# A change to a kernel

A Trainium2 kernel in raw Bass. Each change is traced through the code before it is run; then its result is given, and at the end why.

## The inputs

From the reference program:

~~~python
D_MODEL = 1024
BATCH = 1
SEQ = 256
DEPTH = 2
ATTN_HEADS = 8
ATTN_HEAD_DIM = 64
ATTN_WIDTH = ATTN_HEADS * ATTN_HEAD_DIM
IDX_HEADS = 4
IDX_HEAD_DIM = 64
MAX_TOPK = 256
Q_BLOCK = 128
HGRN_HEADS = 4
HGRN_KEY_DIM = 128
HGRN_VAL_DIM = 128
HGRN_F_WIDTH = HGRN_HEADS * HGRN_KEY_DIM
HGRN_WIDTH = HGRN_HEADS * HGRN_VAL_DIM
HGRN_CHUNK = 64
D_FF = -(-8 * D_MODEL // (3 * 256)) * 256
ROPE_THETA = 10000.0
EPS = 1e-6
IN_WIDTHS = (ATTN_WIDTH, ATTN_WIDTH, ATTN_WIDTH,
             IDX_HEADS * IDX_HEAD_DIM, IDX_HEAD_DIM, IDX_HEADS,
             HGRN_F_WIDTH, HGRN_F_WIDTH, HGRN_WIDTH, HGRN_WIDTH,
             D_MODEL, D_MODEL)
D_IN = sum(IN_WIDTHS)
DEPTH_2 = 1
D_MIX = D_MODEL
ATTN_WIDTH_2 = D_MIX // 2
HEAD_DIM = 64
N_HEADS = ATTN_WIDTH_2 // HEAD_DIM
CONV_WIDTH = D_MIX - ATTN_WIDTH_2
CONV_GROUPS = CONV_WIDTH // HEAD_DIM
CONV_K = 31
D_IN_2 = 3 * ATTN_WIDTH_2 + N_HEADS + 2 * CONV_WIDTH
D_FF_2 = int(math.ceil((8 * D_MODEL / 3) / 256) * 256)
def setup_inputs(seed=0):
    out = dict(first_inputs(seed))
    for name, value in second_inputs(seed + 1).items():
        if name != "x":
            out[name + "_2"] = value
    return out
def setup_inputs(seed=0):
    import zlib
    import numpy as np
    out = dict(_drawn_inputs(seed))
    spreads = {}
    factors = {'norm_mix': 4.07,
     'norm_ffn': 4.4,
     'q_norm': 8.0,
     'k_norm': 8.0,
     'hgrn_norm': 8.0,
     'hgrn_lower_bound': 6.234,
     'conv_b_2': 64.0,
     'conv_ln_g_2': 37.312,
     'conv_ln_b_2': 200.0,
     'mix_pre_g_2': 13.019,
     'mix_post_g_2': 34.224,
     'ffn_pre_g_2': 27.312,
     'ffn_post_g_2': 36.6,
     'ada_b_2': 4.0}
    for name, (base, spread) in spreads.items():
        noise = np.random.default_rng([zlib.crc32(name.encode()), seed]).standard_normal(out[name].shape)
        drawn = base * np.exp(spread * noise) if base else spread * noise
        out[name] = __import__('jax').numpy.asarray(drawn.astype(out[name].dtype))
    for name, factor in factors.items():
        out[name] = (out[name] * factor).astype(out[name].dtype)
    return out
~~~

## The kernel

This version passes the check below. Parts that the changes do not touch are left out, as marked.

~~~python
import math
from contextlib import ExitStack
import numpy as np
import concourse.bass as bass
from concourse import mybir
F32 = mybir.dt.float32
F32R = mybir.dt.float32r
I32 = mybir.dt.int32
U8 = mybir.dt.uint8
ALU = mybir.AluOpType
ACT = mybir.ActivationFunctionType
AX = mybir.AxisListType.X
P = 128
D = 1024
T = 256
NT = T // P
KC = D // P
DH = 64
# ... lines 19 to 23 left out
FF = 2816
FS = FF // 256
CONV_K = 31
SCALE = DH ** -0.5
# ... lines 28 to 32 left out
RAW = 6
SPL = 3
UC = 256
# ... lines 36 to 47 left out
PADW = T + CONV_K - 1
# ... lines 49 to 60 left out
        for name, w, kind, n in (("aq", W_AQ, "tw", 2), ("ak", W_AK, "tw", 2), ("av", W_AV, "tw", 2),
                                 ("hf", W_HF, "fm", 2), ("hq", W_HQ, "fm", 2), ("hg", W_HG, "fm", 2),
                                 ("ga", W_GA, "fm", 2), ("hi", W_HI, "tw", 2)):
# ... lines 64 to 69 left out
    for name, w, kind in (("gate0", V_GATE, "fm"), ("val0", V_VAL, "fm"), ("f", V_F, "fm"),
                          ("q0", V_Q, "fm"), ("q1", V_Q + UC, "fm"), ("k0", V_K, "fm"), ("k1", V_K + UC, "fm"),
                          ("v0", V_V, "tm"), ("v1", V_V + UC, "tm"),
                          ("gate1", V_GATE + UC, "fm"), ("val1", V_VAL + UC, "fm")):
# ... lines 74 to 77 left out
UNITS = plan_units()
# ... lines 79 to 85 left out
def dmas_of(m):
    return 2 if UNITS[m][0] == "merge" else 1
LANDED = []
for _m in range(len(UNITS)):
# ... lines 90 to 102 stand in the diff
    count, bank, last, out = {"act": 0, "dve": 0, "gu": 0}, 0, {}, []
    for u in UNITS:
        e = evac_engine(u)
        banks, free = [], []
        if e:
            count[e] += 1
        if u[0] == "tw" and e:
            banks = out[-1][0]
# ... lines 111 to 117 stand in the diff
                bank = (bank + 1) % 4
            for x in banks if e else []:
                last[x] = (e, count[e])
        out.append((banks, free, count[e] if e else 0))
    return out
BANKS = plan_banks()
def build(nc, a, out):
    base = (nc.sbuf_base + 31) // 32 * 32
    def at(name, shape, dt, off_kb):
        return nc.alloc_sbuf_tensor_at(name, shape, dt, offset=base + int(off_kb * 1024))[:]
# ... lines 128 to 130 left out
    xT = at("xT", [P, KC, T], F32, 96)
    hh = at("h_hi", [P, KC, T], F32R, 104)
    hl = at("h_lo", [P, KC, T], F32R, 112)
    hn = at("h_norm", [P, KC, T], F32, 120)
    rel = at("rel", [P, IH, T], F32, 120)
    ytm = at("y_tm", [P, NT, 512], F32, 120)
    scr = at("scratch", [P, RH, T], F32, 124)
# ... lines 138 to 143 stand in the diff
    hk = at("hgrn_k", [P, RH, T], F32, 132)
    qT = at("qT", [P, 4, T], F32, 136)
# ... lines 146 to 163 left out
    AT = at("AT", [P, RH, 3, P], F32, 167)
# ... lines 165 to 179 left out
    sg = [at(f"silu_g{i}", [P, 512], F32, 183 + 2 * i) for i in range(2)]
    gu = at("gu", [P, 512], F32, 187)
    gu_h = [at(f"gu_hi{i}", [P, 2, T], F32R, 189 + 2 * i) for i in range(2)]
# ... lines 183 to 197 stand in the diff
        top[0] += (int(np.prod(shape[1:])) * (1 if dt == U8 else 4) + 31) // 32 * 32
        return t
# ... lines 200 to 203 left out
    ones = small("ones", [P, P])
# ... lines 205 to 214 left out
    den = small("row_sum", [P, NT, H])
    cact = small("c_act", [P, KC])
# ... lines 217 to 222 stand in the diff
    inv = con[:, CCOLS["inv"][0]:CCOLS["inv"][0] + 32]
    eps = con[:, CCOLS["eps"][0]:CCOLS["eps"][0] + 1]
    def pc(name, i=0, n=1):
        o = COLS[name][0] + i
        return par[:, o:o + n]
    S = [nc.alloc_psum_tensor(f"stream{i}", [P, 512], F32)[:] for i in range(4)]
    A = [nc.alloc_psum_tensor(f"steps{i}", [P, 512], F32)[:] for i in range(4)]
    sem = nc.alloc_semaphore
    class Event:
        def __init__(self, name, n=1):
            self.sem, self.n, self.seen = sem(name), n, 0
        def at(self, b, i=0):
            return self.sem, b * self.n + i + 1
        def upto(self, b):
            return self.sem, (b + 1) * self.n
# ... lines 238 to 240 left out
        def step(self):
            self.count += 1
            self.last = (self.sem, self.count)
            return self.sem, 1
        def mark(self, event):
            event.seen += 1
            self.last = (event.sem, event.seen)
            return event.sem, 1
# ... lines 249 to 259 left out
    n_sq, n_ms, n_rs, n_hn, n_hi, n_lo = (Event(n, k) for n, k in (
        ("norm_squares", 4), ("norm_sum", 1), ("norm_rstd", 1), ("norm_out", 4), ("norm_hi", 4), ("norm_lo", 4)))
    n_fold, p_fold = Event("norm_squares_folded", 4), Event("post_squares_folded", 4)
    p_sq, p_ms, p_rs = Event("post_squares", 4), Event("post_sum"), Event("post_rstd")
    x_hi, x_lo, n_rt, rt_set = Event("x_gained_hi", 4), Event("x_gained_lo", 4), Event("rstd_turned"), Event("rstd_of_token_set")
    sg_silu, d_part = Event("gate_silu_set", 2), Event("down_part", 3)
    x_new = Event("x_updated", 4)
    y_copied = Event("y2_copied", 4)
    x2_new = Event("x2_updated", 4)
    ada_out = Event("ada_evacuated")
# ... lines 270 to 275 stand in the diff
    qk_sq, qk_ss, qk_rs, qk_rot, qk_t, qkT_set = (Event(n, k) for n, k in (
        ("qk_squares", 2), ("qk_sums", 2), ("qk_rstd", 2), ("qk_rotated", 2), ("qk_transposed", 4), ("qkT_set", 4)))
    a_lg, a_mx, a_ex, a_pt, a_pte, a_pv, a_y, a_yt, a_hi, a_lo = (Event(n, k) for n, k in (
# ... lines 279 to 281 left out
        Event(n, k) for n, k in (
            ("keys_set", 1), ("decayed", 16),
            ("pair_products", 18), ("recurrence_out", 2), ("o_squares", 2), ("o_sum", 2), ("o_rstd", 2),
            ("yh_set", 1), ("yh_hi_set", 1), ("yh_lo_set", 1), ("pairs_taken", 10), ("blocks_copied", 6)))
# ... lines 286 to 288 left out
    f_gu, f_hi, f_lo = Event("gu_set", FS), Event("gu_hi_set", FS), Event("gu_lo_set", FS)
    evac["gu"] = f_gu.sem
    c_diag, c_tap, c_pe = Event("diagonals_set", 4), Event("last_chunk_summed"), Event("last_chunk_set")
    c_f, c_cum, c_conv, c_ms, c_mu, c_cen, c_sq, c_var, c_rs, c_aff, c_act, c_hi, c_lo = (
        Event(n, k) for n, k in (
            ("f_parts", 1), ("cum_set", 1), ("conv_set", 1), ("conv_sum", 1), ("conv_mean", 1),
            ("conv_centred", 1), ("conv_squares", 1), ("conv_var", 1), ("conv_rstd", 1), ("conv_affine", 4),
            ("conv_silu", 4), ("conv_hi_set", 4), ("conv_lo_set", 4)))
# ... lines 297 to 303 left out
        return 2048 if UNITS[m][0] in ("down", "merge") else (4 if UNITS[m][0] == "tw" else KC) * ncols(m)
    def bank(m, i=0):
        return S[BANKS[m][0][i]]
    def evacuated(m):
        return evac[evac_engine(UNITS[m])], BANKS[m][2]
# ... lines 309 to 333 left out
        slot, done = raw[m % RAW], landed[m % RAW]
        if m >= RAW:
            sp.wait_ge(*lo_at(m - RAW))
        kind, b, name, c, w = UNITS[m]
# ... lines 338 to 355 left out
    def _(sp):
# ... lines 357 to 366 left out
        for j in range(4):
            sp.wait_ge(*x2_new.at(1, j))
            sp.dma_start(out.rearrange("(c p) t -> p c t", p=P)[:, 2 * j:2 * j + 2, :],
                         xT[:, 2 * j:2 * j + 2, :]).then_inc(out_done, 16)
        sp.wait_ge(out_done, 64)
    @block.tensor
    def _(pe):
        cur = [0]
        def three(dst, w_h, w_l, x_h, x_l, start, stop):
# ... lines 376 to 382 stand in the diff
                kind, b, name, _, _ = UNITS[m]
                w = ncols(m)
                n_k = {"down": 2, "tw": 4}.get(kind, KC)
                hi = wh[m % SPL][:, 0:held(m)]
                lo = wl[m % SPL][:, 0:held(m)]
                hi = hi.rearrange("p (k n) -> p k n", k=n_k)
                lo = lo.rearrange("p (k n) -> p k n", k=n_k)
                pe.wait_ge(*lo_at(m))
                for e, c in BANKS[m][1]:
                    pe.wait_ge(evac[e], c)
                if m in ada_unit:
# ... lines 394 to 400 stand in the diff
                if kind == "tm":
                    for t in range(NT):
                        ts = slice(P * t, P * t + P)
                        for k in range(KC):
                            ready(k)
                            dst = bank(m)[:, UC * t:UC * t + w]
# ... lines 407 to 409 left out
                elif kind == "tw":
                    k0 = 0 if first_half(UNITS[m]) else 4
                    for t in range(NT):
                        ts = slice(P * t, P * t + P)
                        for k in range(4):
                            ready(k0 + k)
                            dst = bank(m, t)[:, 0:w]
# ... lines 417 to 419 left out
                elif kind == "merge":
                    for half, (x_h, x_l) in enumerate(((ya_h, ya_l), (yh_h, yh_l))):
                        ready(4 * half)
                        for n in range(2):
                            for k in range(4):
                                ws = (slice(None), 4 * half + k, slice(P * n, P * n + P))
                                mm = three(bank(m, half)[:, T * n:T * n + T], hi[ws], lo[ws], x_h[:, k, :],
                                           x_l[:, k, :], k == 0, k == 3)
                elif kind == "down":
# ... lines 429 to 431 left out
                    for n in range(KC):
                        for k in range(2):
                            ws = (slice(None), k, slice(P * n, P * n + P))
# ... lines 435 to 437 left out
                        if name == FS - 1 and n in (1, 3, 5):
                            mm.then_inc(d_part.sem, 1)
                else:
                    for n in range(w // P):
                        for k in range(KC):
                            ready(k)
                            ws = (slice(None), k, slice(P * n, P * n + P))
# ... lines 445 to 452 stand in the diff
                pe.wait_ge(evac[e], c)
            pe.wait_ge(ada_summed, ADA_LAYER * (b + 1))
            for j in range(2 * ADA_LAYER):
                mm = pe.matmul(S[ada_bank[b]][:, j:j + 1], ada_sum[:, j // 2, P * (j % 2):P * (j % 2) + P], ones[:, 0:1],
                               start=True, stop=True)
            mm.then_inc(ada_done, 1)
        def norm_sum(ni):
            for j in range(4):
# ... lines 461 to 467 stand in the diff
            mm.then_inc(p_ms.sem, 1)
        def normed(ni, pairs=range(4)):
            return {2 * j: [n_lo.at(ni, j)] for j in pairs}
        def gained(ni, pairs=range(4)):
            return {2 * j: [x_lo.at(ni, j)] for j in pairs}
# ... lines 473 to 479 left out
        def attend(b, qt, free):
            n_s = P * (qt + 1)
            qs = slice(P * qt, P * qt + P)
            B = A
# ... lines 484 to 531 left out
        def out_block(m, k, n, x_h, x_l, kk):
            ws = (slice(None), k, slice(P * n, P * n + P))
            hi = wh[m % SPL].rearrange("p (k n) -> p k n", k=KC)
            lo = wl[m % SPL].rearrange("p (k n) -> p k n", k=KC)
            return three(bank(m)[:, T * n:T * n + T], hi[ws], lo[ws], x_h[:, kk, :], x_l[:, kk, :], k == 0 and n == 0,
                         k == KC - 1)
        def first_outs():
# ... lines 539 to 548 left out
            for i in range(SPL):
# ... lines 550 to 553 left out
                        mm = out_block(m + i, 4 + k, n, yc_h, yc_l, k)
# ... lines 555 to 561 stand in the diff
            stream(1)
            pe.wait_ge(*n_rs.at(2 * b + 1))
            stream(3)
            stream(3 * FS - 5, normed(2 * b + 1))
        def mixer(b):
            ni = 2 * b
# ... lines 568 to 570 left out
            pe.wait_ge(*n_rs.at(ni))
# ... lines 572 to 647 left out
            for c in range(RH):
                if c % 2 == 0:
                    pe.wait_ge(*pair_free(b, 7, c // 2))
                dst = A[2 + c // 2][:, T * (c % 2):T * (c % 2) + T]
# ... lines 652 to 657 left out
            for i in range(2):
                pe.wait_ge(*r_sq.at(b, i))
                pe.matmul(A[i][:, :], ones, scr[:, 2 * i:2 * i + 2, :].rearrange("p c t -> p (c t)"), start=True,
                          stop=True).then_inc(r_var.sem, 1)
            stream(1)
            stream(1, {0: [a_lo.upto(b)], 4: [r_lo.at(b)]})
            stream(3)
            stream(1, {2 * j: [g_lo.at(b, j)] for j in range(4)})
            stream(3)
            feed_forward(b)
# ... lines 668 to 676 stand in the diff
        next(first)
        stream(1)
        next(first)
        stream(1)
        next(second)
        pe.wait_ge(*evacuated(unit(2, "v1")))
# ... lines 683 to 693 left out
        mm.then_inc(c_ms.sem, 1)
        next(second)
        pe.wait_ge(*c_sq.at(0))
        for k in range(4):
            mm = pe.matmul(conv_bank[:, 0:T], ones, scr[:, k, :], start=k == 0, stop=k == 3)
        mm.then_inc(c_var.sem, 1)
        first_outs()
# ... lines 701 to 707 stand in the diff
    def _(act):
        lane = Lane("act_lane")
# ... lines 710 to 715 left out
        def f(out_, in_, func, **kw):
            return act.activation(out_, in_, func, **kw)
# ... lines 718 to 725 left out
        def step():
            cur[0] += 1
        def split_ahead():
            split(cur[0] - 1 + SPL)
        def tick(n=1):
            for _ in range(n):
                step()
                split_ahead()
        def here():
            return cur[0] - 1
        def emptied():
            lane.last = (evac["act"], BANKS[here()][2])
            return evac["act"], 1
        def unit_in(m=None):
            act.wait_ge(unit_done, (here() if m is None else m) + 1)
        def b2(m):
            return bank(m).rearrange("p (c t) -> p c t", c=2)
        def rstd(dst, src, n, ev_in, ev_out):
            act.preload_act_table_set("natural_log_exp_and_others")
            act.wait_ge(*ev_in)
# ... lines 746 to 783 stand in the diff
            B = A
            act.wait_ge(*a_mx.at(b, qt))
            for h in range(H):
                ins = f(pr[:, h, 0:n_s], pr[:, h, 0:n_s], ACT.Exp, scale=SCALE, bias=mx[:, qt, h:h + 1],
                        accum_out=den[:, qt, h:h + 1])
                if h == H - 1:
                    ins.then_inc(*lane.mark(a_ex))
                else:
                    ins.then_inc(*lane.step())
            yield
            n_b = 2 * (qt + 1)
            for i in range(n_b):
                act.wait_ge(*a_pt.at(b, (0, 2)[qt] + i))
                if qt == 0:
                    dst = prT[:, 4 * i:4 * i + 4, 0, :]
                else:
                    dst = prT[:, 2 * i:2 * i + 2, :, :].rearrange("p h s q -> p (h s) q")
                f(dst, B[i].rearrange("p (n q) -> p n q", n=4), ACT.Copy).then_inc(*lane.mark(a_pte))
            yield
            act.wait_ge(*a_yt.at(b, qt))
            src = (B[3] if qt == 0 else B[1]).rearrange("p (c q) -> p c q", c=4)
# ... lines 805 to 813 stand in the diff
                    f(sg[i % 2], sg[i % 2], ACT.Silu).then_inc(*lane.mark(sg_silu))
                    if i == 0:
                        normed_hi(2 * b + 1)
                else:
                    unit_in()
                    if i >= 2:
                        act.wait_ge(*f_gu.at(b, i - 2))
                    f(sg[i % 2], bank(here()), ACT.Silu).then_inc(*emptied())
                tick()
                act.wait_ge(*f_gu.at(b, i))
# ... lines 824 to 830 left out
        def wide_evac(dst, c=0):
            for t in range(NT):
                how = dict(scale=rs_t[:, t:t + 1]) if scaled_after(UNITS[here()]) else {}
                ins = f(dst[:, t, :], bank(here(), t)[:, c:c + dst.shape[2]], ACT.Copy, **how)
                ins.then_inc(*(emptied() if t == NT - 1 else lane.step()))
        def mixer(b, x_ready):
# ... lines 837 to 985 left out
            for j in range(4):
                tick()
                act.wait_ge(*g_mix.at(b, j))
                f(hh[:, 2 * j:2 * j + 2, :].rearrange("p c t -> p (c t)"), mixa[j % 2], ACT.Copy).then_inc(*lane.mark(g_hi))
            for j in range(4):
                step()
                act.wait_ge(*evacuated(UOUT[b] + j))
                gained_hi(2 * b + 1, lambda k: pc("norm_ffn", 8 * b + k), j)
                split_ahead()
                square(2 * b + 1, j)
            feed_forward(b)
        def qk_rstd(b, i):
            rstd(qss[:, i, :], qss[:, i, :], DH, qk_ss.at(b, i), qk_rs)
# ... lines 999 to 1005 stand in the diff
            f(sgate, b2(here()), ACT.Sigmoid).then_inc(*emptied())
        def diagonals(n):
            for j in range(8 * n, min(8 * n + 8, CONV_K)):
# ... lines 1009 to 1015 stand in the diff
        z = bank(here())[0:8, 0:T]
        bf = pc("b_f")[0:8, :]
        f(lfa, z, ACT.Abs, bias=bf).then_inc(*lane.step())
        act.wait_ge(*lane.last)
        f(lfa, lfa, ACT.Exp, scale=-1.0).then_inc(*lane.step())
        act.wait_ge(*lane.last)
        f(lfa, lfa, ACT.Ln, bias=1.0).then_inc(*lane.mark(c_f))
        for i, dst in enumerate((qT, kT)):
# ... lines 1024 to 1045 left out
        f(rs, conv_bank[:, T:2 * T], ACT.Copy, scale=1.0 / 512).then_inc(*lane.mark(c_mu))
        next(second)
        act.wait_ge(*c_cen.at(0))
        f(scr, cv, ACT.Square).then_inc(*lane.mark(c_sq))
        act.preload_act_table_set("natural_log_exp_and_others")
        rstd(rs, conv_bank[:, 0:T], 512, c_var.at(0), c_rs)
        for c in range(4):
            act.wait_ge(*c_aff.at(0, c))
            f(cv[:, c, :], cv[:, c, :], ACT.Silu, bias=pc("ln_b", c)).then_inc(*lane.mark(c_act))
# ... lines 1055 to 1061 stand in the diff
    @block.vector
    def _(dve):
        lane = Lane("dve_lane")
        cur = [0]
        tt, ts_, stt = dve.tensor_tensor, dve.tensor_scalar, dve.scalar_tensor_tensor
# ... lines 1067 to 1076 left out
        def step():
            cur[0] += 1
        def split_ahead():
            split(cur[0] - 1 + SPL)
        def tick(n=1):
            for _ in range(n):
                step()
                split_ahead()
        def here():
            return cur[0] - 1
        def unit_in(m=None):
            dve.wait_ge(unit_done, (here() if m is None else m) + 1)
        def emptied():
            lane.last = (evac["dve"], BANKS[here()][2])
            return evac["dve"], 1
# ... lines 1092 to 1101 stand in the diff
                fold(j, n_sq.at(ni, j), n_fold)
        def scaled_evac(dst):
# ... lines 1104 to 1126 stand in the diff
            low(3)
        def modulation(b):
# ... lines 1129 to 1131 left out
            tt(flat, S[ada_bank[b]][:, 0:n], pc("ada_b", n * b, n), ALU.add).then_inc(*lane.mark(ada_out))
# ... lines 1133 to 1178 left out
        def attend(b, qt, bias):
            n_s = P * (qt + 1)
            B = A
# ... lines 1182 to 1227 left out
        def sum_ada(i):
# ... lines 1229 to 1231 left out
            ts_(acc, w[:, 0, :], cact[:, 0:1], None, ALU.mult).then_inc(*lane.step())
            for k in range(1, KC):
                dve.wait_ge(*lane.last)
                ins = stt(acc, w[:, k, :], cact[:, k:k + 1], acc, ALU.mult, ALU.add)
                ins.then_inc(*(lane.step() if k < KC - 1 else (ada_summed, 1)))
        def feed_forward(b):
            if b < 2:
                dve.wait_ge(*cact_set.at(0))
            if b == 1:
                dve.wait_ge(ada_done, 1)
# ... lines 1242 to 1247 stand in the diff
                    scaled_evac(sg[i % 2].rearrange("p (c t) -> p c t", c=2))
                    if i == 0:
                        normalise(2 * b + 1, lambda k: pc("norm_ffn", 8 * b + k))
                tick()
                if late:
                    dve.wait_ge(*sg_silu.at(b, i))
# ... lines 1254 to 1266 stand in the diff
                tt(gu_l[i % 2].rearrange("p c t -> p (c t)"), gu,
                          gu_h[i % 2].rearrange("p c t -> p (c t)").bitcast(F32), ALU.subtract).then_inc(*lane.mark(f_lo))
# ... lines 1269 to 1274 left out
        def mixer(b):
# ... lines 1276 to 1299 left out
            tt(ikr[:, :, 0:DH], ikw[:, :, 0:DH], rot[:, :, 0:DH], ALU.add).then_inc(*lane.step())
            tt(ikr[:, :, DH:P], ikw[:, :, 0:DH], rot[:, :, 0:DH], ALU.add).then_inc(*lane.mark(i_rot))
# ... lines 1302 to 1307 left out
            else:
                modulation(0)
# ... lines 1310 to 1316 stand in the diff
                pass
            tick()
# ... lines 1319 to 1335 left out
            for c in range(RH):
                ts_(scr[:, c, :], scr[:, c, :], oml[:, b, c:c + 1], lbs[:, b, c:c + 1], ALU.mult, ALU.add).then_inc(*lane.step())
                ins = ts_(hk[:, c, :], hk[:, c, :], oml[:, b, c:c + 1], None, ALU.mult)
# ... lines 1339 to 1385 left out
            for j in range(4):
# ... lines 1387 to 1397 left out
                tt(hl[:, gs, :].rearrange("p c t -> p (c t)"), mixa[j % 2],
                          hh[:, gs, :].rearrange("p c t -> p (c t)").bitcast(F32), ALU.subtract).then_inc(*lane.mark(g_lo))
                split_ahead()
            for j in range(4):
                step()
                unit_in()
                x = xT[:, 2 * j:2 * j + 2, :].rearrange("p c t -> p (c t)")
                tt(x, bank(here()), x, ALU.add).then_inc(*emptied())
                gained_lo(2 * b + 1, lambda k: pc("norm_ffn", 8 * b + k), j)
# ... lines 1407 to 1412 stand in the diff
                else:
# ... lines 1414 to 1426 stand in the diff
                    dve.wait_ge(*lane.last)
                stt(ytmp[:, c % 2, :], y2[:, c, :], g(c), rs, ALU.mult, ALU.mult).then_inc(*lane.step())
                if c % 2:
# ... lines 1430 to 1437 stand in the diff
            tt(m, b0, b1, ALU.max).then_inc(*lane.step())
            dve.wait_ge(*lane.last)
            tt(lbt[:, 0, :], b0, m, ALU.subtract).then_inc(*lane.step())
            tt(lbt[:, 1, :], b1, m, ALU.subtract).then_inc(*lane.mark(lb_max))
            dve.wait_ge(*lb_exp.at(0))
            tt(lbt[:, 2, :], lbt[:, 0, :], lbt[:, 1, :], ALU.add).then_inc(*lane.step())
# ... lines 1444 to 1455 left out
        def setup_rope():
# ... lines 1457 to 1469 left out
            for i, (dst, turn, add) in enumerate(((sinT[:, :, 32:64], 0.0, 0.0), (cosT[:, :, 0:32], 0.25, math.pi / 2))):
# ... lines 1471 to 1483 left out
                ins = ts_(dst, r, -math.pi * (1 - 1e-7), None, ALU.max)
                ins.then_inc(*lane.mark(rope_arg)) if i else ins.then_inc(*lane.step())
        def setup_tables():
            dve.wait_ge(*rope_trig.at(0))
            dve.tensor_copy(cosT[:, :, 32:64], cosT[:, :, 0:32]).then_inc(*lane.step())
            ts_(sinT[:, :, 0:32], sinT[:, :, 32:64], -1.0, None, ALU.mult).then_inc(*lane.step())
            dve.wait_ge(*lane.last)
        dve.memset(ones, 1.0).then_inc(*lane.mark(ones_set))
# ... lines 1492 to 1499 stand in the diff
        dve.wait_ge(ada_out.sem, 2)
        ts_(gain[:, 1, :], mod[:, 4, :], 1.0, None, ALU.add).then_inc(*lane.step())
# ... lines 1502 to 1514 stand in the diff
                    o = COLS["conv_w"][0] + CONV_K * c + j
                    w, src = par[:, o:o + 1], upad[:, c, j:j + T]
                    if j == 0:
                        ts_(cv[:, c, :], src, w, pc("conv_b", c), ALU.mult, ALU.add).then_inc(*lane.step())
                    else:
# ... lines 1520 to 1527 stand in the diff
        unit_in()
        m = here()
        dve.wait_ge(*c_f.at(0))
        ts_(lfm, bank(m)[0:8, 0:T], pc("b_f")[0:8, :], 0.0, ALU.add, ALU.min).then_inc(*emptied())
        dve.wait_ge(*lane.last)
        tt(lfm, lfm, lfa, ALU.subtract).then_inc(*lane.step())
# ... lines 1534 to 1555 left out
        tick()
# ... lines 1557 to 1563 stand in the diff
        next(second)
        dve.wait_ge(*c_mu.at(0))
        dve.wait_ge(*c_pe.at(0))
        tt(cv, cv, rs.unsqueeze(1).broadcast_to([P, 4, T]), ALU.subtract).then_inc(*lane.mark(c_cen))
        next(second)
        dve.wait_ge(*c_rs.at(0))
        for c in range(4):
            stt(cv[:, c, :], cv[:, c, :], pc("ln_g", c), rs, ALU.mult, ALU.mult).then_inc(*lane.mark(c_aff))
        for c in range(4):
# ... lines 1573 to 1583 stand in the diff
        post(1, lambda c: gain[:, 3, c:c + 1])
# ... lines 1585 to 1633 left out
~~~

## The check

Each version is built for the chip and then run in the instruction-level simulator with its race detector on. The run must end, and the outputs must be finite and agree with the reference within bounds. A version can fail by a data race, a semaphore race, a deadlock, NaN or inf, wrong values, a read of memory that it has not written, or a refusal by the build. The simulator fills memory that was never written with NaN and refuses most reads of bytes that still belong to an earlier tile.

## Change 1, to the kernel above

~~~diff
--- before.py
+++ after.py
@@ -90,13 +90,15 @@
     LANDED.append((LANDED[_m - RAW] if _m >= RAW else 0) + 16 * dmas_of(_m))
 def scaled_after(u):
     return u[1] < 2 and (u[2] in ("ix0", "ix1", "aq0", "aq1", "ak0", "ak1") or u[0] in ("gate", "up") and u[2] < 2)
+def shifted(u):
+    return u[1] == 2 and (u[2] in ("gate0", "val0") or u[0] in ("gate", "up") and u[2] == 0)
 def first_half(u):
     return u[0] == "tw" and u[2][-1] == "0"
 def evac_engine(u):
     kind, b, name = u[:3]
     if kind == "up":
         return "gu"
-    if kind == "merge" or (kind == "out" and b < 2) or (kind == "gate" and scaled_after(u)) or name in ("val0", "val1", "f"):
+    if kind == "merge" or (kind == "out" and b < 2) or (kind == "gate" and scaled_after(u)) or name in ("val0", "val1", "f") or shifted(u):
         return "dve"
     return None if kind == "down" or first_half(u) else "act"
 def plan_banks():
@@ -111,7 +113,7 @@
             for x in banks:
                 last[x] = (e, count[e])
         elif e or first_half(u):
-            for _ in range(2 if u[0] in ("merge", "tw") else 1):
+            for _ in range(2 if u[0] in ("merge", "tw") or shifted(u) else 1):
                 banks.append(bank)
                 if bank in last:
                     free.append(last[bank])
@@ -138,6 +140,8 @@
     rs = at("rstd", [P, T], F32, 198)
     xg_h = at("x_gained_hi", [P, KC, T], F32R, 167)
     xg_l = at("x_gained_lo", [P, KC, T], F32R, 175)
+    xs_h = at("x_shifted_hi", [P, KC, T + 2], F32R, 166.5)
+    xs_l = at("x_shifted_lo", [P, KC, T + 2], F32R, 174.75)
     q_tm = at("q_tm", [P, NT, 512], F32, 128)
     k_tm = at("k_tm", [P, NT, 512], F32, 132)
     hq = at("hgrn_q", [P, RH, T], F32, 128)
@@ -183,15 +187,15 @@
     gu_l = [at(f"gu_lo{i}", [P, 2, T], F32R, 193 + 2 * i) for i in range(2)]
     upad = at("conv_in", [P, 4, PADW], F32, 183)
     cv = at("conv_acc", [P, 4, T], F32, 188)
-    diag = [at(f"conv_diagonal{j}", [P, P], F32, (195, 155, 148, 132)[j // 8] + 0.5 * (j % 8)) for j in range(CONV_K)]
+    diag = [at(f"conv_diagonal{j}", [P, P], F32, (194, 155, 148, 132)[j // 8] + 0.5 * (j % 8)) for j in range(CONV_K)]
     yc_h = at("conv_out_hi", [P, 4, T], F32R, 148)
     yc_l = at("conv_out_lo", [P, 4, T], F32R, 155)
     sgate = at("conv_gate", [P, 2, T], F32, 192)
     lfa = at("f_abs", [8, T], F32, 152)
     lfm = at("f_min", [8, T], F32, 153)
     cumn = at("cum_f", [P, T], F32, 154)
-    y2 = at("y2", [P, KC, T], F32, 159)
-    ytmp = at("y2_term", [P, 2, T], F32, 167)
+    y2 = at("y2", [P, KC, T], F32, 128)
+    ytmp = at("y2_term", [P, 2, T], F32, 136)
     top = [base + 199 * 1024]
     def small(name, shape, dt=F32):
         t = nc.alloc_sbuf_tensor_at(name, shape, dt, offset=top[0])[:]
@@ -217,6 +221,7 @@
     mod = small("mod", [P, 6, KC])
     gain = small("gain2", [P, 4, KC])
     rs_t = small("rstd_of_token", [P, NT])
+    sbias = at("shift_product", [P, 2, 2], F32, 146)
     assert top[0] <= nc.sbuf_usable_end, top[0] - nc.sbuf_usable_end
     ident = con[:, 0:P]
     vis = con[:, CCOLS["vis"][0]:CCOLS["vis"][0] + 256]
@@ -270,6 +275,7 @@
     ada_unit = (U0[1] + 4, U0[2] + 2)
     ada_bank = [BANKS[m][0][0] for m in ada_unit]
     gains_set = Event("gains_set")
+    sh_hi, sh_lo, v_sig, g_silu = (Event(n) for n in ("shift_hi", "shift_lo", "value_gate_set", "shifted_silu_set"))
     i_rot, i_t, iT_set = Event("index_rotated", 2), Event("index_transposed", 2), Event("index_T_set", 2)
     s_mm, s_relu, s_used, s_sel = (Event(n, k) for n, k in (
         ("score_products", 2), ("score_relu", 2), ("relu_used", 2), ("selected", 2)))
@@ -376,7 +382,7 @@
             pe.matmul(dst, w_h, x_h, start=start, stop=False, skip_group_check=True)
             pe.matmul(dst, w_h, x_l, start=False, stop=False, skip_group_check=True)
             return pe.matmul(dst, w_l, x_h, start=False, stop=stop, skip_group_check=True)
-        def stream(count, before=None):
+        def stream(count, before=None, between=None):
             for _ in range(count):
                 m = cur[0]
                 cur[0] += 1
@@ -394,7 +400,7 @@
                     pe.wait_ge(*ada_out.at(0, b - 1))
                 wait = dict(before or {})
                 before = None
-                h_h, h_l = (xg_h, xg_l) if scaled_after(UNITS[m]) else (hh, hl)
+                h_h, h_l = (xg_h, xg_l) if scaled_after(UNITS[m]) else (xs_h, xs_l) if shifted(UNITS[m]) else (hh, hl)
                 def ready(k):
                     for x in wait.pop(k, ()):
                         pe.wait_ge(*x)
@@ -445,8 +451,10 @@
                             x_h, x_l, kk = h_h, h_l, k
                             if kind == "out" and b == 2:
                                 x_h, x_l, kk = (ya_h, ya_l, k) if k < 4 else (yc_h, yc_l, k - 4)
-                            mm = three(bank(m)[:, T * n:T * n + T], hi[ws], lo[ws], x_h[:, kk, :], x_l[:, kk, :],
-                                       k == 0, k == KC - 1)
+                            dst = bank(m, n)[:, 0:T + 2] if shifted(UNITS[m]) else bank(m)[:, T * n:T * n + T]
+                            mm = three(dst, hi[ws], lo[ws], x_h[:, kk, :], x_l[:, kk, :], k == 0, k == KC - 1)
+                            if between and n == 0 and k % 2:
+                                between(k // 2)
                 mm.then_inc(unit_done, 1)
         def modulation(b):
             for e, c in BANKS[ada_unit[b]][1]:
@@ -461,7 +469,15 @@
                 pe.wait_ge(*n_fold.at(ni, j))
                 mm = pe.matmul(A[0][:, 0:T], ones, hn[:, 2 * j, :], start=j == 0, stop=j == 3)
             mm.then_inc(n_ms.sem, 1)
+        def square_sum(ni, j):
+            pe.wait_ge(*n_sq.at(ni, j))
+            for k in (2 * j, 2 * j + 1):
+                mm = pe.matmul(A[0][:, 0:T], ones, hn[:, k, :], start=k == 0, stop=k == KC - 1)
+            if j == 3:
+                mm.then_inc(n_ms.sem, 1)
         def post_sum(i):
+            if i:
+                pe.wait_ge(*y_copied.at(0, 0))
             for j in range(4):
                 pe.wait_ge(*p_fold.at(i, j))
                 mm = pe.matmul(A[0][:, 0:T], ones, hn[:, 2 * j, :], start=j == 0, stop=j == 3)
@@ -555,7 +571,10 @@
                 mm.then_inc(unit_done, 1)
         def feed_forward(b):
             if b == 2:
-                stream(3 * FS, normed(5))
+                pe.wait_ge(*sh_lo.at(1))
+                stream(1, gained(5), between=lambda j: square_sum(5, j))
+                stream(1)
+                stream(3 * FS - 2, normed(5))
                 return
             stream(1, gained(2 * b + 1))
             norm_sum(2 * b + 1)
@@ -668,9 +687,12 @@
         pe.wait_ge(*ones_set.at(0))
         mixer(0)
         mixer(1)
+        pe.wait_ge(*sh_lo.at(0))
+        stream(1, gained(4))
         norm_sum(4)
         modulation(1)
-        stream(7, normed(4))
+        stream(1)
+        stream(5, normed(4))
         pe.wait_ge(*c_cum.at(0))
         first = attend(2, 0, [evacuated(unit(2, "k1"))])
         second = attend(2, 1, [a_pte.at(2, 1)])
@@ -701,7 +723,6 @@
         pe.wait_ge(*c_rs.at(0))
         stream(1)
         post_sum(0)
-        norm_sum(5)
         feed_forward(2)
         post_sum(1)
     @block.scalar
@@ -746,38 +767,41 @@
             f(dst, src, ACT.Ln, scale=1.0 / n, bias=eps[0:dst.shape[0], :]).then_inc(*lane.step())
             act.wait_ge(*lane.last)
             f(dst, dst, ACT.Exp, scale=-0.5).then_inc(*lane.mark(ev_out))
+        def shift_hi(i):
+            f(xs_h[:, :, T:T + 2], mod[:, 3 * i, :].unsqueeze(2).broadcast_to([P, KC, 2]), ACT.Copy).then_inc(*lane.mark(sh_hi))
+        def shifted_in(dst, m, func, event):
+            act.wait_ge(*evacuated(m))
+            for c in range(2):
+                ins = f(dst[:, c, :], dst[:, c, :], func, bias=sbias[:, 0, c:c + 1])
+                ins.then_inc(*(lane.mark(event) if c else lane.step()))
         def gained_hi(ni, g, j):
+            dst = xg_h if ni < 4 else xs_h[:, :, 0:T]
             for k in (2 * j, 2 * j + 1):
-                ins = f(xg_h[:, k, :], xT[:, k, :], ACT.Copy, scale=g(k))
+                ins = f(dst[:, k, :], xT[:, k, :], ACT.Copy, scale=g(k))
                 ins.then_inc(*(lane.mark(x_hi) if k % 2 else lane.step()))
         def square(ni, j):
             f(hn[:, 2 * j:2 * j + 2, :], xT[:, 2 * j:2 * j + 2, :], ACT.Square).then_inc(*lane.mark(n_sq))
         def normed_hi(ni):
             for j in range(4):
                 act.wait_ge(*n_hn.at(ni, j))
-                f(hh[:, 2 * j:2 * j + 2, :], hn[:, 2 * j:2 * j + 2, :], ACT.Copy).then_inc(*lane.mark(n_hi))
-        def norm(ni, x_ready, meanwhile=None):
-            for j in range(4):
-                act.wait_ge(*x_ready(j))
-                f(hn[:, 2 * j:2 * j + 2, :], xT[:, 2 * j:2 * j + 2, :], ACT.Square).then_inc(*lane.mark(n_sq))
-            if meanwhile:
-                meanwhile()
-            rstd(rs, A[0][:, 0:T], D, n_ms.at(ni), n_rs)
-            normed_hi(ni)
+                if ni < 4:
+                    f(hh[:, 2 * j:2 * j + 2, :], hn[:, 2 * j:2 * j + 2, :], ACT.Copy).then_inc(*lane.mark(n_hi))
+                else:
+                    for k in (2 * j, 2 * j + 1):
+                        ins = f(hh[:, k, :], hn[:, k, :], ACT.Identity, bias=mod[:, 3 * (ni - 4), k:k + 1])
+                        ins.then_inc(*(lane.mark(n_hi) if k % 2 else lane.step()))
         def post(i, src):
             for j in range(4):
                 ins, ready, ev = src(j)
+                if j == 3:
+                    act.preload_act_table_set("natural_log_exp_and_others")
                 act.wait_ge(*ready)
-                ins_ = f(y2[:, 2 * j:2 * j + 2, :], ins, ACT.Copy)
-                if ev is None:
-                    ins_.then_inc(*lane.mark(y_copied))
-                else:
-                    ins_.then_inc(*ev)
+                f(hn[:, 2 * j:2 * j + 2, :], ins, ACT.Square).then_inc(*lane.mark(p_sq))
+                f(y2[:, 2 * j:2 * j + 2, :], ins, ACT.Copy).then_inc(*(ev or lane.mark(y_copied)))
+                if ev:
                     lane.last = (ev[0], BANKS[UOUT[2] + j][2])
-                act.wait_ge(*lane.last)
-                f(hn[:, 2 * j:2 * j + 2, :], y2[:, 2 * j:2 * j + 2, :], ACT.Square).then_inc(*lane.mark(p_sq))
-                if i == 0:
-                    tick()
+                    if j < 3:
+                        tick()
             rstd(rs, A[0][:, 0:T], D, p_ms.at(i), p_rs)
         def attend(b, qt):
             n_s = P * (qt + 1)
@@ -805,9 +829,14 @@
             f(ya_h[:, :, P * qt:P * qt + P], src, ACT.Copy).then_inc(*lane.mark(a_hi))
             yield
         def feed_forward(b):
+            if b == 2:
+                rstd(rs, A[0][:, 0:T], D, n_ms.at(5), n_rs)
             for i in range(FS):
                 tick()
-                if scaled_after(UNITS[here()]):
+                if shifted(UNITS[here()]):
+                    shifted_in(sg[i].rearrange("p (c t) -> p c t", c=2), here(), ACT.Silu, g_silu)
+                    normed_hi(5)
+                elif scaled_after(UNITS[here()]):
                     if i == 0:
                         rstd(rs, A[0][:, 0:T], D, n_ms.at(2 * b + 1), n_rs)
                     act.wait_ge(*evacuated(here()))
@@ -999,7 +1028,16 @@
         act.wait_ge(gains_in, 16)
         mixer(0, lambda j: (x_in[j], 16))
         mixer(1, lambda j: x_new.at(0, j))
-        norm(4, lambda j: x_new.at(1, j), split_ahead)
+        act.wait_ge(*gains_set.at(0))
+        shift_hi(0)
+        for j in range(4):
+            act.wait_ge(*x_new.at(1, j))
+            gained_hi(4, lambda k: gain[:, 0, k:k + 1], j)
+            if j:
+                square(4, j - 1)
+        square(4, 3)
+        split_ahead()
+        rstd(rs, A[0][:, 0:T], D, n_ms.at(4), n_rs)
         def value_gate():
             tick()
             unit_in()
@@ -1009,7 +1047,9 @@
                 o = COLS["conv_w"][0] + CONV_K * 3 + j
                 ins = f(diag[j], ident, ACT.Copy, scale=par[:, o:o + 1])
                 ins.then_inc(*(lane.mark(c_diag) if j in (7, 15, 23, CONV_K - 1) else lane.step()))
-        value_gate()
+        tick()
+        normed_hi(4)
+        shifted_in(sgate, here(), ACT.Sigmoid, v_sig)
         tick(2)
         act.preload_act_table_set("natural_log_exp_and_others")
         unit_in()
@@ -1055,7 +1095,13 @@
             act.wait_ge(*lane.last)
             f(yc_h[:, c, :], cv[:, c, :], ACT.Copy).then_inc(*lane.mark(c_hi))
         post(0, lambda j: (b2(UOUT[2] + j), (unit_done, UOUT[2] + j + 1), (evac["act"], 1)))
-        norm(5, lambda j: x2_new.at(0, j))
+        act.wait_ge(*gains_set.at(1))
+        shift_hi(1)
+        for j in range(4):
+            act.wait_ge(*x2_new.at(0, j))
+            gained_hi(5, lambda k: gain[:, 1, k:k + 1], j)
+            square(5, j)
+        tick()
         feed_forward(2)
         post(1, lambda j: (A[j].rearrange("p (c t) -> p c t", c=2),
                            d_part.at(2, j) if j < 3 else (unit_done, len(UNITS)), None))
@@ -1092,10 +1138,22 @@
         def fold(j, squares, done):
             dve.wait_ge(*squares)
             tt(hn[:, 2 * j, :], hn[:, 2 * j, :], hn[:, 2 * j + 1, :], ALU.add).then_inc(*lane.mark(done))
+        def shift_lo(i):
+            dve.wait_ge(*sh_hi.at(i))
+            tt(xs_l[:, :, T:T + 2], mod[:, 3 * i, :].unsqueeze(2).broadcast_to([P, KC, 2]),
+               xs_h[:, :, T:T + 2].bitcast(F32), ALU.subtract).then_inc(*lane.mark(sh_lo))
+        def shifted_evac(dst, i, done):
+            unit_in()
+            for c in range(2):
+                tt(dst[:, c, :], bank(here(), c)[:, 0:T], rs, ALU.mult).then_inc(*lane.step())
+            for c in range(2):
+                ins = dve.tensor_copy(sbias[:, i, c:c + 1], bank(here(), c)[:, T:T + 1])
+                ins.then_inc(*(emptied() if c and done else lane.step()))
         def gained_lo(ni, g, j):
+            hi, lo = (xg_h, xg_l) if ni < 4 else (xs_h[:, :, 0:T], xs_l[:, :, 0:T])
             dve.wait_ge(*x_hi.at(ni, j))
             for k in (2 * j, 2 * j + 1):
-                ins = stt(xg_l[:, k, :], xT[:, k, :], g(k), xg_h[:, k, :].bitcast(F32), ALU.mult, ALU.subtract)
+                ins = stt(lo[:, k, :], xT[:, k, :], g(k), hi[:, k, :].bitcast(F32), ALU.mult, ALU.subtract)
                 ins.then_inc(*(lane.mark(x_lo) if k % 2 else lane.step()))
         def squares_folded(ni, pairs=range(4)):
             for j in pairs:
@@ -1104,23 +1162,19 @@
             unit_in()
             tt(dst, bank(here()).rearrange("p (c t) -> p c t", c=2), rs.unsqueeze(1).broadcast_to([P, 2, T]), ALU.mult)\
                 .then_inc(*emptied())
-        def norm(ni, g, shift=None, meanwhile=None, folded=0):
-            squares_folded(ni, range(folded, 4))
-            if meanwhile:
-                meanwhile()
-            normalise(ni, g, shift)
         def normalise(ni, g, shift=None):
             def low(j):
                 dve.wait_ge(*n_hi.at(ni, j))
+                if shift:
+                    for k in (2 * j, 2 * j + 1):
+                        ins = stt(hl[:, k, :], hn[:, k, :], shift(k), hh[:, k, :].bitcast(F32), ALU.add, ALU.subtract)
+                        ins.then_inc(*(lane.mark(n_lo) if k % 2 else lane.step()))
+                    return
                 tt(hl[:, 2 * j:2 * j + 2, :], hn[:, 2 * j:2 * j + 2, :], hh[:, 2 * j:2 * j + 2, :].bitcast(F32),
                    ALU.subtract).then_inc(*lane.mark(n_lo))
             dve.wait_ge(*n_rs.at(ni))
             for k in range(KC):
                 ins = stt(hn[:, k, :], xT[:, k, :], g(k), rs, ALU.mult, ALU.mult)
-                if shift:
-                    ins.then_inc(*lane.step())
-                    dve.wait_ge(*lane.last)
-                    ins = ts_(hn[:, k, :], hn[:, k, :], shift(k), None, ALU.add)
                 ins.then_inc(*(lane.mark(n_hn) if k % 2 else lane.step()))
                 if k % 2 and k > 1:
                     low(k // 2 - 1)
@@ -1242,6 +1296,11 @@
             for i in range(FS):
                 tick()
                 late = scaled_after(UNITS[here()])
+                shift = shifted(UNITS[here()])
+                if shift:
+                    dve.wait_ge(*n_rs.at(5))
+                    shifted_evac(sg[i].rearrange("p (c t) -> p c t", c=2), 0, True)
+                    normalise(5, lambda k: gain[:, 1, k:k + 1], lambda k: mod[:, 3, k:k + 1])
                 if late:
                     if i == 0:
                         dve.wait_ge(*n_rs.at(2 * b + 1))
@@ -1254,13 +1313,22 @@
                     s3 = sg[i % 2].rearrange("p (c t) -> p c t", c=2)
                     tt(s3, s3, rs.unsqueeze(1).broadcast_to([P, 2, T]), ALU.mult).then_inc(*lane.step())
                     dve.wait_ge(*lane.last)
-                else:
+                elif not shift:
                     dve.wait_ge(evac["act"], BANKS[here() - 1][2])
                 unit_in()
                 if i:
                     dve.wait_ge(*f_hi.at(b, i - 1))
                     dve.wait_ge(*f_lo.at(b, i - 1))
-                tt(gu, bank(here()), sg[i % 2], ALU.mult).then_inc(*lane.mark(f_gu))
+                if shift:
+                    g3 = gu.rearrange("p (c t) -> p c t", c=2)
+                    shifted_evac(g3, 1, False)
+                    dve.wait_ge(*lane.last)
+                    dve.wait_ge(*g_silu.at(0))
+                    for c in range(2):
+                        ins = stt(g3[:, c, :], g3[:, c, :], sbias[:, 1, c:c + 1], sg[i][:, T * c:T * c + T], ALU.add, ALU.mult)
+                        ins.then_inc(*(lane.mark(f_gu) if c else lane.step()))
+                else:
+                    tt(gu, bank(here()), sg[i % 2], ALU.mult).then_inc(*lane.mark(f_gu))
                 dve.wait_ge(*f_hi.at(b, i))
                 if i >= 2:
                     dve.wait_ge(unit_done, UFF[b] + 3 * (i - 2) + 5)
@@ -1310,7 +1378,7 @@
                 dve.wait_ge(*lane.last)
                 ts_(gain[:, 0, :], mod[:, 1, :], 1.0, None, ALU.add).then_inc(*lane.step())
                 dve.wait_ge(*lane.last)
-                tt(gain[:, 0, :], gain[:, 0, :], pc("mix_pre", 0, 8), ALU.mult).then_inc(*lane.step())
+                tt(gain[:, 0, :], gain[:, 0, :], pc("mix_pre", 0, 8), ALU.mult).then_inc(*lane.mark(gains_set))
             tick(2)
             qk(b, 0, q_tm)
             for _ in select(b, 0):
@@ -1407,6 +1475,9 @@
                 split_ahead()
             squares_folded(2 * b + 1)
             feed_forward(b)
+            if b:
+                shift_lo(0)
+            next_gain = (lambda k: gain[:, 0, k:k + 1]) if b else (lambda k: pc("norm_mix", 8 + k))
             for j in range(4):
                 if j < 3:
                     dve.wait_ge(*d_part.at(b, j))
@@ -1414,13 +1485,12 @@
                     unit_in()
                 x = xT[:, 2 * j:2 * j + 2, :].rearrange("p c t -> p (c t)")
                 tt(x, A[j], x, ALU.add).then_inc(*lane.mark(x_new))
-                if b == 0 and j:
-                    gained_lo(2, lambda k: pc("norm_mix", 8 + k), j - 1)
-            if b == 0:
-                gained_lo(2, lambda k: pc("norm_mix", 8 + k), 3)
-                squares_folded(2)
-                split_ahead()
-        def post(i, g, folds_norm=None):
+                if j:
+                    gained_lo(2 * b + 2, next_gain, j - 1)
+            gained_lo(2 * b + 2, next_gain, 3)
+            squares_folded(2 * b + 2)
+            split_ahead()
+        def post(i, g):
             dve.wait_ge(*p_rs.at(i))
             for c in range(KC):
                 if c % 2 == 0 and c:
@@ -1430,8 +1500,8 @@
                     dve.wait_ge(*lane.last)
                     x = xT[:, c - 1:c + 1, :]
                     tt(x, x, ytmp, ALU.add).then_inc(*lane.mark(x2_new))
-                    if folds_norm and c > 1:
-                        fold(c // 2 - 1, n_sq.at(folds_norm, c // 2 - 1), n_fold)
+                    if i == 0 and c > 1:
+                        gained_lo(5, lambda k: gain[:, 1, k:k + 1], c // 2 - 1)
         def setup_lb():
             b0, b1 = pc("lb", 0, 4), pc("lb", 4, 4)
             m = lbt[:, 3, :]
@@ -1492,8 +1562,11 @@
         dve.wait_ge(gains_in, 16)
         mixer(0)
         mixer(1)
-        dve.wait_ge(*lane.last)
-        norm(4, lambda k: gain[:, 0, k:k + 1], lambda k: mod[:, 0, k:k + 1], meanwhile=split_ahead)
+        step()
+        dve.wait_ge(*n_rs.at(4))
+        shifted_evac(sgate, 0, True)
+        normalise(4, lambda k: gain[:, 0, k:k + 1], lambda k: mod[:, 0, k:k + 1])
+        split_ahead()
         modulation(1)
         dve.memset(upad[:, :, 0:CONV_K - 1], 0.0).then_inc(*lane.step())
         ts_(vis, vis, -NEG, None, ALU.add).then_inc(*lane.step())
@@ -1502,13 +1575,7 @@
         tt(gain[:, 2, :], mod[:, 2, :], pc("mix_post", 0, 8), ALU.mult).then_inc(*lane.step())
         tt(gain[:, 3, :], mod[:, 5, :], pc("ffn_post", 0, 8), ALU.mult).then_inc(*lane.step())
         dve.wait_ge(*lane.last)
-        tt(gain[:, 1, :], gain[:, 1, :], pc("ffn_pre", 0, 8), ALU.mult).then_inc(*lane.step())
-        def values(j):
-            unit_in()
-            m = here()
-            dve.wait_ge(*evacuated(m - 1))
-            tt(upad[:, 2 * j:2 * j + 2, CONV_K - 1:PADW], bank(m).rearrange("p (c t) -> p c t", c=2), sgate,
-               ALU.mult).then_inc(*emptied())
+        tt(gain[:, 1, :], gain[:, 1, :], pc("ffn_pre", 0, 8), ALU.mult).then_inc(*lane.mark(gains_set))
         def conv(taps, chunks):
             for j in taps:
                 for c in chunks:
@@ -1520,8 +1587,13 @@
                         dve.wait_ge(lane.sem, lane.count + 1 - len(chunks))
                         ins = stt(cv[:, c, :], src, w, cv[:, c, :], ALU.mult, ALU.add)
                         ins.then_inc(*(lane.mark(c_conv) if j == CONV_K - 1 and c == 2 else lane.step()))
-        tick(2)
-        values(0)
+        tick()
+        shifted_evac(cv[:, 2:4, :], 1, True)
+        dve.wait_ge(*lane.last)
+        dve.wait_ge(*v_sig.at(0))
+        for c in range(2):
+            stt(upad[:, c, CONV_K - 1:PADW], cv[:, 2 + c, :], sbias[:, 1, c:c + 1], sgate[:, c, :], ALU.add, ALU.mult)\
+                .then_inc(*lane.step())
         dve.wait_ge(*lane.last)
         conv(range(0, 2), (0, 1))
         tick()
@@ -1557,7 +1629,10 @@
         next(first)
         conv(range(26, CONV_K), (0, 1))
         tick()
-        values(1)
+        unit_in()
+        dve.wait_ge(*evacuated(here() - 1))
+        tt(upad[:, 2:4, CONV_K - 1:PADW], bank(here()).rearrange("p (c t) -> p c t", c=2), sgate, ALU.mult)\
+            .then_inc(*emptied())
         next(second)
         dve.wait_ge(*lane.last)
         conv(range(CONV_K), (2,))
@@ -1573,11 +1648,13 @@
             dve.wait_ge(*c_hi.at(0, c))
             tt(yc_l[:, c, :], cv[:, c, :], yc_h[:, c, :].bitcast(F32), ALU.subtract).then_inc(*lane.mark(c_lo))
         for j in range(4):
-            tick()
+            if j < 3:
+                tick()
             fold(j, p_sq.at(0, j), p_fold)
-        post(0, lambda c: gain[:, 2, c:c + 1], folds_norm=5)
-        dve.wait_ge(*lane.last)
-        norm(5, lambda k: gain[:, 1, k:k + 1], lambda k: mod[:, 3, k:k + 1], folded=3)
+        shift_lo(1)
+        post(0, lambda c: gain[:, 2, c:c + 1])
+        gained_lo(5, lambda k: gain[:, 1, k:k + 1], 3)
+        tick()
         feed_forward(2)
         for j in range(4):
             fold(j, p_sq.at(1, j), p_fold)
~~~

### Trace

1. The diff, hunk by hunk.
- `shifted(u)` names layer-2 `gate0`, `val0`, and FF gate 0 and up 0. The gates' and `val0`'s evacuation is "dve", and each takes two S banks.
- New `xs_h`, `xs_l`; `diag` 0 to 7 move to 194; `y2` goes to 128, `ytmp` to 136; `sbias` is added at 146; new events.
- PE: `stream(between=)`, `square_sum`, 258-column outputs, new stream counts, and a `y_copied` wait.
- ACT: `shift_hi`, `shifted_in`, Identity with bias, reworked `post`, moved ticks.
- DVE: `shift_lo`, `shifted_evac`, new lows in `normalise`, `gained_lo` for ni 4 and 5, and `gains_set` marks.

2. Bytes. `xs_h` is 8·258·4 = 8256 B, from 166.5 to 174.5625 KiB. `xs_l` runs from 174.75 to 182.8125, below `sg` at 183. `diag[7]` ends at 198, where `rs` begins, and `diag[0]` starts where `sgate` (192 to 194) ends. `sbias` is 16 B. `y2` spans 128 to 136 and `ytmp` 136 to 138, over `q_tm`, `k_tm`, `qT` and diagonals 24 to 30. Those have served their purpose before the outs. The placement of `ya_h` and `ya_l`, still read by out units when `y2` is first written, is left out. The sharers of 146 and 194 are also left out.

3. Can a 258-column product fit? It takes 1032 B of a 2048 B bank, and each n has its own bank through `bank(m, n)[:, 0:T + 2]`. The Trainium skill's PSUM page makes `first_mm` clear a whole bank in the written quadrants. Two banks keep the groups apart. The free size is 258, below 512.

4. Bank plan. Let `gate0` get x, x+1. Then `val0` gets x+2, x+3 and f gets x. `ada_unit[1]` is U0[2]+2, which is f, so PE `modulation(1)` writes S[x]. Does that overwrite undrained `gate0` data? It waits on f's free pair, which is `gate0`'s DVE count. That evacuation needs `n_rs(4)`, from `norm_sum(4)`, issued earlier on PE. `val0` does not touch S[x] between modulation and its DVE read, and f waits for `ada_out`. The order holds, with no cycle. How `conv_bank` is chosen is left out.

5. Layer-2 entry, ACT and DVE. ACT waits `gains_set.at(0)`, marked in DVE `mixer(1)` after `gain[:, 0, :]`. `shift_hi(0)` writes columns 256 and 257, and `shift_lo(0)` waits `sh_hi`. For j=0: `x_new` → `gained_hi(4,0)`. DVE does x update 1 and then `gained_lo(4,0)`, which waits for x_hi 4·4+0+1 = 17. Middle j=2 needs 19, last j=3 needs 20. If ni 0 to 3 supply 16 marks, as the passing layers' `x_lo.at(ni, j)` indexing implies, these agree. Both columns and values are finished before PE, by `sh_lo.at(0)` and `gained(4)`.

6. Could the old down units still read memory being overwritten? `xs_*` overlay `xg_*`, last read by early FF units of layer 1. `shift_hi(0)` comes after the ACT feed-forward, whose waits on later `f_gu` cover them. `sgate` and `cv[:, 2:4]` overlay `gu_h` and `gu_l`, but DVE writes them after `unit_in()` for `gate0` and `val0`. TensorE matmuls complete in program order per the Trainium skill's TensorE page, so the downs are complete.

7. Tick counts. DVE formerly did split, tick, tick. Now it does split in the mixer, `step()`, split, tick, giving two steps and three splits again. ACT keeps split, tick, tick(2). PE streams 1+1+5 = 7. The split for `gate0`+3 needs only `gate0` done, and PE `gate0` needs no `n_lo`. `normed_hi(4)` precedes `shifted_in` on ACT. DVE reaches the `v_sig` wait after `normalise`, so no cycle appears.

8. Scalars. In `shifted_evac` the two bias copies come last. The `emptied()` increment sits on the second. ACT waits that count through `evacuated(m)`, and VectorE is a strict FIFO in the PSUM page. For `val0`, `dve.wait_ge(*lane.last)` names that evacuation count before `stt` reads `sbias[:, 1]`. The stale-scalar hazard on the VectorE page is covered by a semaphore. For up 0, `done` is False, lane.last is the final step, and it is waited as well. `gu` is then completed in place, and `f_gu` is incremented once, on c=1, matching the "gu" plan.

9. The arithmetic. The product is W·(g·x), multiplied by `rs`, plus column T, which is W·shift. Sigmoid and Silu add the bias before the function; the value and up paths use (product + bias)·gate. In `normalise`, hh is the rounding of hn + shift, and hl is (hn + shift) − hh. The `mod` index 3·(ni−4) gives 0 and 3. Values agree. Identity takes a [P,1] bias legally, and each DVE `tensor_tensor` reads only one PSUM operand.

10. `post(0)`. Square and Copy both read the PSUM bank, and the Copy releases it last. ACT ticks three times for j<3 and once later, four in all. DVE has three plus one. After three ticks the split has reached UOUT+5, which is up 0. PE can run `gate` 0 (UOUT+4) and up 0, while gate 1 awaits the fourth tick. `fold(3)` precedes `shift_lo(1)`, so PE's `p_ms` cannot wait for `sh_hi(1)`. No deadlock.

11. Is `rs` overwritten while DVE still uses it in `post(0)`? The next ACT rstd waits `n_ms(5)`, which needs `n_sq(5,3)`, hence `x2_new(0,3)`, after the last multiply by `rs`. `gained_lo(5)` runs for j=0,1,2 at c=3,5,7 and for 3 afterwards. It waits for `x_hi`, itself after `x2_new`.

12. `square_sum`. `between` fires at n==0, k=1,3,5,7. It reads `hn` pairs after `n_sq(5,j)` and opens A[0] with k==0, stopping at k==7. The stream group lives in S, so no bits are shared. ACT read A[0] for the previous rstd before `p_rs`, hence before these squares. The fold removal also removes `n_fold` waits for ni=5, the last ni, so no count is shifted.

13. FF gate 0 in DVE: wait `n_rs(5)`, evacuate, then `normalise(5)`. ACT does Silu and then `normed_hi(5)`. PE streams up 0 without `normed`, then gate 1 with `normed(5)`: 1+1+31 = 33 = 3·11. Both DVE and ACT tick once for gate 0, after `n_ms(5)` can be produced.

14. `post_sum(1)` overwrites A[0] while ACT may still copy it, since Square now comes first. `y_copied` is first marked at `post(1)` j=0, because `post(0)` uses `ev`. The PE wait for 1 names that copy exactly. The fold waits cover the Square.

15. `gains_set` is marked at `gain[:, 0]` and at `gain[:, 1]`, so at(0)=1 and at(1)=2. It existed before, and whether an omitted line also marks it cannot be read here. In the printed lines `mod[:, 3]` precedes the second mark, as `ada_out` reaches 2 first.

16. Weighing. No printed line gives a fault. The riskiest new access is the PE overwrite of A[0] after Square and Copy, closed by `pe.wait_ge(*y_copied.at(0, 0))`. Next is the reuse of S[x] by `modulation(1)`, closed by f's free pair. The remaining risk is in unseen address sharers of 128 to 138, 146 and 194, and in `conv_bank`. The forecast is a pass.

Verdict before the run: it passes the check (chance of passing: 79 in 100).

### Result

The version passed the check. It also gave the right result on a Trainium2 chip.

## Why change 1 passed

A near version failed with a data race:

~~~text
RaceCondition: Single-core race (core 0)
WRITE(conv_diagonal6_134) without proper synchronization with prior op READ(rstd_68) which is DVE instruction #956, but this WRITE is only synchronized with DVE instructions through #947.
Prior Instruction I-13201 : DVE TensorTensor out=[dt.float32@conv_acc_127_set+768:[[1024, 128], [1, 256]]] in=[dt.float32@stream3_set:[[512, 128], [1, 256]], dt.float32@rstd_68_set:[[256, 128], [1, 256]]] op=AluOpType.mult  update:S[dve_lane]++1
[cut]
~~~

From that version to this one:

~~~diff
--- before.py
+++ after.py
@@ -188,5 +188,5 @@
     upad = at("conv_in", [P, 4, PADW], F32, 183)
     cv = at("conv_acc", [P, 4, T], F32, 188)
-    diag = [at(f"conv_diagonal{j}", [P, P], F32, (195, 155, 148, 132)[j // 8] + 0.5 * (j % 8)) for j in range(CONV_K)]
+    diag = [at(f"conv_diagonal{j}", [P, P], F32, (194, 155, 148, 132)[j // 8] + 0.5 * (j % 8)) for j in range(CONV_K)]
     yc_h = at("conv_out_hi", [P, 4, T], F32R, 148)
     yc_l = at("conv_out_lo", [P, 4, T], F32R, 155)
@@ -477,4 +477,6 @@
                 mm.then_inc(n_ms.sem, 1)
         def post_sum(i):
+            if i:
+                pe.wait_ge(*y_copied.at(0, 0))
             for j in range(4):
                 pe.wait_ge(*p_fold.at(i, j))
~~~

The easiest place to break was the end of `rs`, at 198 to 199 KiB. The near version based the first diagonals at 195, so `diag[6]` began at 195 + 3 = 198, on `rs`. This version bases them at 194, so `diag[7]` ends at 198.

The message names the pair: the DVE read is #956, while the write of `conv_diagonal6` is synchronized only through #947. The read's output, `conv_acc` + 768 elements, is `cv[:, 3, :]`. It is therefore the c=1 multiply of `shifted_evac(cv[:, 2:4, :], 1, True)` for `val0`, a read of `rs` that this change adds.

The kernel before had the same overlap at 195. There the last reads of `rs` before the diagonals were those of `normalise(4)`, and ACT passed `act.wait_ge(*n_hn.at(ni, j))` after them. The ACT call that writes this diagonal is in left-out lines.

The deciding rule comes from the message and the code's offsets: a write needs an ordering after an earlier read of the same bytes.

The second line, `pe.wait_ge(*y_copied.at(0, 0))`, waits for 1. It orders the A[0] matmuls after the copy, which now follows the Square. The near run stopped earlier, so a failure without this wait alone is not run.

The trace in hindsight. The forecast was right. Step 14 closed the A[0] reuse with `y_copied` at 1, and step 2 found that the diagonals end where `rs` begins. One remark is false: step 2 says that the sharers of 194 are left out, and step 16 counts them as unseen, but the printed `gu_l[0]` spans 193 to 195 KiB, so the moved `diag[0]` and `diag[1]` lie on it. That overlap did no harm in this run. Step 2 treated the end at `rs` only as geometry: it did not ask why 195 became 194, nor tie the boundary to the new `val0` read of `rs`. Steps 2, 4, 15 and 16 left doubts on unseen lines: further sharers of 128 to 138, 146 and 194, the choice of `conv_bank`, and other marks of `gains_set`. The passing run and the right result on the chip show no fault from these; they do not print the lines.

To carry over. When a change adds a later read of a buffer on one engine, such as `rs` in a deferred scaling, list every buffer whose bytes overlap it and check that each next writer waits for the new last read, not the old one.
